# A change to a kernel

A Trainium2 kernel in Tile. Each change is traced through the code before it is run; then its result is given, and at the end why.

## The inputs

From the reference program:

~~~python
D_MODEL = 1024
BATCH = 1
SEQ = 1024
DEPTH = 1
CHUNK = 64
EPS = 1e-6
GDN_HEADS = 4
GDN_DK = 128
GDN_DV = 128
GDN_CONV = 4
ATT_HEADS = 8
ATT_DH = 64
ATT_BAND = 9
REL_CLIP = 128
D_FF = 2816
FFN_CONV = 3
KEY_A = GDN_HEADS * GDN_DK
VAL_A = GDN_HEADS * GDN_DV
WIDTH_B = ATT_HEADS * ATT_DH
IN_SIZES = (KEY_A, KEY_A, VAL_A, VAL_A, GDN_HEADS, GDN_HEADS,
            WIDTH_B, WIDTH_B, WIDTH_B, D_MODEL, D_MODEL)
IN_SPLITS = tuple(sum(IN_SIZES[:i + 1]) for i in range(len(IN_SIZES) - 1))
D_IN = sum(IN_SIZES)
CONV_A = 2 * KEY_A + VAL_A
kernel_name = "hybrid_gdn_bandattn_convffn"
_drawn_inputs = setup_inputs
def setup_inputs(seed: int = 0) -> dict:
    key = jax.random.key(seed)
    ks = jax.random.split(key, 20)
    f32 = jnp.float32
    nrm = lambda k, shape, s: jax.random.normal(k, shape, f32) * s
    gain = lambda k, shape: 1.0 + 0.02 * jax.random.normal(k, shape, f32)
    dt = jnp.exp(jax.random.uniform(ks[4], (DEPTH, GDN_HEADS), f32, np.log(1e-3), np.log(1e-1)))
    return {
        "x": nrm(ks[0], (BATCH, SEQ, D_MODEL), 1.0),
        "norm_mix_w": gain(ks[1], (DEPTH, D_MODEL)),
        "w_in": nrm(ks[2], (DEPTH, D_MODEL, D_IN), D_MODEL ** -0.5),
        "conv_qkv_w": nrm(ks[3], (DEPTH, GDN_CONV, CONV_A), GDN_CONV ** -0.5),
        "a_log": jnp.log(jax.random.uniform(ks[5], (DEPTH, GDN_HEADS), f32, 1.0, 16.0)),
        "dt_bias": dt + jnp.log(-jnp.expm1(-dt)),
        "gdn_norm_w": gain(ks[6], (DEPTH, GDN_DV)),
        "w_branch_a": nrm(ks[7], (DEPTH, VAL_A, D_MODEL), VAL_A ** -0.5),
        "w_branch_b": nrm(ks[8], (DEPTH, WIDTH_B, D_MODEL), WIDTH_B ** -0.5),
        "rel_bias": nrm(ks[9], (DEPTH, ATT_HEADS, 2 * REL_CLIP + 1), 0.5),
        "w_out": nrm(ks[10], (DEPTH, D_MODEL, D_MODEL), D_MODEL ** -0.5),
        "norm_ffn_w": gain(ks[11], (DEPTH, D_MODEL)),
        "w_up": nrm(ks[12], (DEPTH, D_MODEL, 2 * D_FF), D_MODEL ** -0.5),
        "conv_ffn_w": nrm(ks[13], (DEPTH, FFN_CONV, 2 * D_FF), FFN_CONV ** -0.5),
        "conv_ffn_b": nrm(ks[14], (DEPTH, 2 * D_FF), 0.02),
        "w_down": nrm(ks[15], (DEPTH, D_FF, D_MODEL), D_FF ** -0.5),
        "norm_final_w": gain(ks[16], (D_MODEL,)),
    }
def setup_inputs(seed=0):
    import zlib
    import numpy as np
    out = dict(_drawn_inputs(seed))
    spreads = {}
    factors = {'norm_mix_w': 4.481,
     'gdn_norm_w': 7.719,
     'norm_ffn_w': 13.458,
     'conv_ffn_b': 13.927,
     'norm_final_w': 8.202,
     'rel_bias': 3.069}
    for name, (base, spread) in spreads.items():
        noise = np.random.default_rng([zlib.crc32(name.encode()), seed]).standard_normal(out[name].shape)
        drawn = base * np.exp(spread * noise) if base else spread * noise
        out[name] = __import__('jax').numpy.asarray(drawn.astype(out[name].dtype))
    for name, factor in factors.items():
        out[name] = (out[name] * factor).astype(out[name].dtype)
    return out
~~~

## The kernel

This version passes the check below. Parts that the changes do not touch are left out, as marked.

~~~python
import itertools
import concourse.bass as bass
import concourse.tile as tile
from concourse import bass_utils, mybir
from concourse._compat import with_exitstack
from contextlib import ExitStack
F32 = mybir.dt.float32
F32R = mybir.dt.float32r
AF = mybir.ActivationFunctionType
ALU = mybir.AluOpType
AX = mybir.AxisListType
PSUM = bass.MemoryType.PSUM
DRAM = bass.MemoryType.DRAM
P = 128
D = 1024
KT = D // P
T = 1024
NT = T // P
HN = 512
CH = 64
GH = 4
AH = 8
FF = 2816
FT = FF // P
EPS = 1e-6
NEG = -1.0e30
GFILL = (1, 3, 4, 1, 0)
AFILL = (0, 0, 0)
AHEAD = 2
LEAD = 1
PRI = 4000
BAND = 640
@with_exitstack
def hybrid_kernel(ctx: ExitStack, tc: tile.TileContext, a, dbg=None):
    nc = tc.nc
    mm = nc.tensor.matmul
    dbg = dbg or {}
    def dump(name, ap):
        if name in dbg:
            nc.sync.dma_start(dbg[name], ap)
    cst = ctx.enter_context(tc.tile_pool(name="cst", bufs=1))
    wst = ctx.enter_context(tc.tile_pool(name="wst", bufs=2))
    big = ctx.enter_context(tc.tile_pool(name="big", bufs=1))
    sml = ctx.enter_context(tc.tile_pool(name="sml", bufs=8))
    stg = ctx.enter_context(tc.tile_pool(name="stg", bufs=2))
    dp = ctx.enter_context(tc.tile_pool(name="dp", bufs=1, space=DRAM))
    BH = big.tile([P, KT, T], F32R, name="BH")
    BL = big.tile([P, KT, T], F32R, name="BL")
    ident = cst.tile([P, P], F32, name="ident")
    mhalf = cst.tile([P, 16], F32, name="mhalf")
    nc.vector.memset(mhalf, -0.5)
    ones = cst.tile([P, 1], F32, name="ones")
    nc.vector.memset(ones, 1.0)
    def rsqrt(out, in_):
        n = in_.shape[-1]
        nc.gpsimd.tensor_tensor(out=out, in0=in_, in1=mhalf[:, 0:n], op=ALU.pow)
    def split(src, hi, lo, eng=None):
        nc.scalar.copy(hi, src)
        (eng or nc.gpsimd).tensor_tensor(out=lo, in0=src, in1=hi.bitcast(F32), op=ALU.subtract)
    def load_w(src):
        nk = src.shape[1]
        raw = wst.tile([P, nk, P], F32, tag="raw", name="wraw")
        nc.sync.dma_start(raw, src)
        hi = wst.tile([P, nk, P], F32R, tag="hi", name="whi")
        lo = wst.tile([P, nk, P], F32R, tag="lo", name="wlo")
        split(raw, hi, lo)
        return hi, lo
    def proj(pool, w, xh, xl, nk, halves=False):
        wh, wl = w
        ps = pool.tile([P, T], F32, tag="mm", name="psproj")
# ... lines 71 to 84 left out
    def proj_half(w, xh, xl, nk, e):
        wh, wl = w
        ps = psP.tile([P, HN], F32, tag="p", name="psph")
        s = slice(e * HN, (e + 1) * HN)
        for k in range(nk):
            mm(ps, wh[:, k, :], xh[:, k, s], start=k == 0, stop=False)
            mm(ps, wh[:, k, :], xl[:, k, s], start=False, stop=False)
            mm(ps, wl[:, k, :], xh[:, k, s], start=False, stop=k == nk - 1)
        return ps, s
    def norm_tile(t, xt, wb, pool, psum, tag):
        junk = pool.tile([P, D], F32, tag="nh", name="junk")
        ssq = sml.tile([P, 1], F32, tag="ssq", name="ssq")
        nc.scalar.activation(junk, xt, AF.Square, accum_out=ssq)
        ms = sml.tile([P, 1], F32, tag="ms", name="ms")
        nc.vector.tensor_scalar(out=ms, in0=ssq, scalar1=1.0 / D, scalar2=EPS, op0=ALU.mult, op1=ALU.add)
        rs = sml.tile([P, 1], F32, tag="rs", name="rs")
        rsqrt(rs, ms)
        ht = pool.tile([P, D], F32, tag="nh", name="ht")
        nc.vector.scalar_tensor_tensor(out=ht, in0=xt, scalar=rs, in1=wb, op0=ALU.mult, op1=ALU.mult)
        s = slice(t * P, (t + 1) * P)
        for e in range(2):
            ps = psum.tile([P, HN], F32, tag=tag, name="pst")
            for i in range(4):
                k = 4 * e + i
                nc.tensor.transpose(out=ps[:, i * P:(i + 1) * P], in_=ht[:, k * P:(k + 1) * P], identity=ident)
            pv = ps.rearrange("p (k t) -> p k t", t=P)
            ks = slice(4 * e, 4 * e + 4)
            nc.scalar.copy(BH[:, ks, s], pv)
            nc.vector.tensor_tensor(out=BL[:, ks, s], in0=pv, in1=BH.bitcast(F32)[:, ks, s], op=ALU.subtract)
    psx = ExitStack()
    psP = psx.enter_context(tc.tile_pool(name="psP", bufs=2, space=PSUM))
    psy = ExitStack()
    psa = psy.enter_context(tc.tile_pool(name="psa", bufs=3, space=PSUM))
    psc = psy.enter_context(tc.tile_pool(name="psc", bufs=3, space=PSUM))
    dO = dp.tile([GH, P, T], F32, name="dO")
    dG = dp.tile([2 * KT, P, T], F32, name="dG")
    def gate_steps(n):
        for _ in range(n):
            i = next(gates, None)
            if i is not None:
                yield from gate(i)
    def gate(i):
        w = load_w(a["w_tiles"][4 * GH + 12 + i])
        gt = stg.tile([P, T], F32, tag="gt", name="gt")
        for e in range(2):
            ps, s = proj_half(w, BH, BL, KT, e)
            nc.scalar.activation(gt[:, s], ps, AF.Tanh, scale=0.5)
            if e == 0:
                yield
        nc.sync.dma_start(dG[i], gt)
        yield
    gates = iter(range(2 * KT))
    def gate_fill(n):
        for _ in gate_steps(n):
            pass
    def weave(main, fill, n_main, n_fill, lead=0):
        done = 0
        for i, _ in enumerate(main):
            while done * n_main < (i + 1 + lead) * n_fill:
                next(fill, None)
                done += 1
        for _ in fill:
            pass
    gx = ExitStack()
    gw = gx.enter_context(tc.tile_pool(name="gw", bufs=1, reuse_waits="tile"))
    gp = gx.enter_context(tc.tile_pool(name="gp", bufs=1, reuse_waits="tile"))
    gc = gx.enter_context(tc.tile_pool(name="gc", bufs=1, reuse_waits="tile"))
    gd = gx.enter_context(tc.tile_pool(name="gd", bufs=2, space=DRAM))
    ones2 = gc.tile([P, P], F32, name="ones2")
    nc.vector.memset(ones2, 1.0)
    prm = gc.tile([P, 129], F32, name="prm")
    nc.sync.dma_start(prm, a["prm"])
    nw = prm[:, 49:57]
    ws = []
    def first_norm(e):
        s = slice(e * HN, (e + 1) * HN)
        rb = psa.tile([P, HN], F32, tag="a", name="rb")
        for i in range(4):
            xt = gp.tile([P, D], F32, tag=("Kd", "U")[i % 2], name="xt", bufs=2)
            nc.sync.dma_start(xt, a["x"][(4 * e + i) * P:(4 * e + i + 1) * P, :])
            if e == 0 and i == 0:
                nc.sync.dma_start(ident, a["consts"][:, 0:P])
            ssq = sml.tile([P, 1], F32, tag="ssq", name="ssq")
            nc.scalar.activation(xt, xt, AF.Square, accum_out=ssq)
            ms = sml.tile([P, 1], F32, tag="ms", name="ms")
            nc.vector.tensor_scalar(out=ms, in0=ssq, scalar1=1.0 / D, scalar2=EPS, op0=ALU.mult, op1=ALU.add)
            rs = sml.tile([P, 1], F32, tag="rs", name="rs")
            rsqrt(rs, ms)
            dg = gp.tile([P, P], F32, tag=("Zt", "tmp", "Z11", "B1")[i], name="dg")
            nc.vector.tensor_scalar_mul(dg, ident, rs)
            mm(rb[:, i * P:(i + 1) * P], ones2, dg, start=True, stop=True)
        if e == 0:
            ws.append(load_w(a["w_tiles"][GH]))
        for q in range(2):
            xT = gp.tile([P, 4, HN], F32, tag="WQ", name="xT", bufs=3)
            for j2 in range(2):
                k2 = 2 * q + j2
                nc.sync.dma_start(xT[:, 2 * j2:2 * j2 + 2, :],
                                  a["xT"][k2 * 256:(k2 + 1) * 256, s].rearrange("(k p) t -> p k t", p=P))
            for j in range(4):
                k = 4 * q + j
                hf = gp.tile([P, HN], F32, tag=("decb", "decT", "mb", "nL")[j], name="hf")
                nc.vector.scalar_tensor_tensor(out=hf, in0=xT[:, j, :], scalar=nw[:, k:k + 1], in1=rb,
                                               op0=ALU.mult, op1=ALU.mult)
                split(hf, BH[:, k, s], BL[:, k, s], nc.vector if j % 2 else nc.gpsimd)
    first_norm(0)
    ws.append(load_w(a["w_tiles"][0]))
    wba = prm[:, 65:129].rearrange("p (k c) -> p k c", c=8)
    wba2 = gc.tile([P, KT, 32], F32R, name="wba2")
    nc.vector.memset(wba2.bitcast(F32), 0.0)
    nc.vector.tensor_copy(wba2[:, :, 0:8], wba)
    nc.vector.tensor_tensor(out=wba2[:, :, 8:16], in0=wba, in1=wba2.bitcast(F32)[:, :, 0:8], op=ALU.subtract)
    cw = prm[:, 0:48].rearrange("p (t j) -> p t j", j=4)
    nc.vector.tensor_scalar_mul(prm[:, 0:49], prm[:, 0:49], 0.5)
    gnw = prm[:, 48:49]
# ... lines 200 to 203 left out
    first_norm(1)
    wraw, whi, wlo = (gw.tile([P, KT, P], dt, tag=tg, name="wv") for dt, tg in ((F32, "sq"), (F32R, "nKs"), (F32R, "Vs")))
    nc.sync.dma_start(wraw, a["w_tiles"][2 * GH])
    split(wraw, whi, wlo)
    ws.append((whi, wlo))
    cm = gc.tile([P, 1024], F32, name="cm")
    nc.sync.dma_start(cm, a["consts"][:, P:P + 1024])
    mle, mle_sw, mgt = cm[:, 0:128], cm[:, 128:256], cm[:, 256:384]
    chA, chB = cm[:, 384:512], cm[:, 512:640]
    mle64, mgt64 = cm[:, 640:704], cm[:, 704:768]
    E8 = cm[:, 768:1024].rearrange("p (a c) -> p a c", c=32)
    baf = gp.tile([P, T], F32, tag="zs", name="baf")
    def ba_half(e):
        s = slice(e * HN, (e + 1) * HN)
        psb = psP.tile([P, HN], F32, tag="p", name="psba")
        for k in range(KT):
            mm(psb[0:32], wba2[:, k, :], BH[:, k, s], start=k == 0, stop=False)
            mm(psb[0:32], wba2[:, k, :], BL[:, k, s], start=False, stop=k == KT - 1)
        nc.scalar.copy(baf[0:32, s], psb[0:32])
    fold = gc.tile([32, 8], F32, name="fold")
    nc.sync.dma_start(fold, a["fold"])
    def decays():
        psg = psa.tile([P, HN], F32, tag="a", name="psbat")
        for p in range(NT):
            mm(psg[:, p * 8:(p + 1) * 8], baf[0:32, p * P:(p + 1) * P], fold, start=True, stop=True)
        bav = psg[:, 0:64].rearrange("p (n c) -> p n c", c=8)
        beta = gc.tile([P, NT, GH], F32, name="beta")
        nc.scalar.activation(beta, bav[:, :, 0:GH], AF.Exp, scale=-1.0)
        nc.vector.tensor_scalar_add(beta, beta, 1.0)
        nc.vector.reciprocal(beta, beta)
        tt = gc.tile([P, NT, GH], F32, name="tt")
        nc.vector.tensor_tensor(out=tt, in0=bav[:, :, GH:8], in1=dtb.unsqueeze(1).broadcast_to([P, NT, GH]), op=ALU.add)
        mx = gc.tile([P, NT, GH], F32, name="mx")
        nc.vector.tensor_scalar_max(mx, tt, 0.0)
        na = gc.tile([P, NT, GH], F32, name="na")
        nc.vector.scalar_tensor_tensor(out=na, in0=mx, scalar=-2.0, in1=tt, op0=ALU.mult, op1=ALU.add)
        y = gc.tile([P, NT, GH], F32, name="y")
        nc.scalar.activation(y, na, AF.Exp)
        u1 = gc.tile([P, NT, GH], F32, name="u1")
        nc.vector.tensor_scalar_add(u1, y, 1.0)
        lnu = gc.tile([P, NT, GH], F32, name="lnu")
        nc.scalar.activation(lnu, u1, AF.Ln)
        dl = gc.tile([P, NT, GH], F32, name="dl")
        nc.vector.scalar_tensor_tensor(out=dl, in0=u1, scalar=-1.0, in1=y, op0=ALU.add, op1=ALU.subtract)
        ru = gc.tile([P, NT, GH], F32, name="ru")
        nc.vector.reciprocal(ru, u1)
        nc.vector.tensor_mul(dl, dl, ru)
        nc.vector.tensor_sub(lnu, lnu, dl)
        nc.vector.tensor_add(lnu, lnu, mx)
        g = gc.tile([P, NT, GH], F32, name="g")
        nc.vector.tensor_tensor(out=g, in0=lnu, in1=nea.unsqueeze(1).broadcast_to([P, NT, GH]), op=ALU.mult)
        ghi = gc.tile([P, NT, GH], F32R, name="ghi")
        glo = gc.tile([P, NT, GH], F32R, name="glo")
        split(g, ghi, glo)
        mleR = gc.tile([P, P], F32R, name="mleR")
        nc.scalar.copy(mleR, mle)
        mgtR = gc.tile([P, P], F32R, name="mgtR")
        nc.scalar.copy(mgtR, mgt)
        psd = psa.tile([P, HN], F32, tag="a", name="psdec")
        gf = g.rearrange("p n h -> p (n h)")
        for i, m in enumerate((mle, mle_sw, mgt, chA, chB)):
            mm(psd[:, i * 32:(i + 1) * 32], m, gf, start=True, stop=True)
        eg = gc.tile([P, 5, NT, GH], F32, name="eg")
        nc.scalar.activation(eg.rearrange("p f n h -> p (f n h)"), psd[:, 0:160], AF.Exp)
        dump("eg", eg.rearrange("p f n h -> p (f n h)"))
        dump("beta", beta.rearrange("p n h -> p (n h)"))
        return beta, g, ghi, glo, mleR, mgtR, eg
    ptA = []
    zts = []
    for i in range(2):
        t_ = gp.tile([P, NT, P], F32, name=f"ptA{i}")
        nc.gpsimd.memset(t_, 0.0)
        ptA.append(t_)
    for i in range(1):
        t_ = gp.tile([P, NT, P], F32, name=f"zt{i}")
        nc.gpsimd.memset(t_, 0.0)
        zts.append(t_)
    def bc3(ap, n):
        return ap.unsqueeze(2).broadcast_to([P, NT, n])
    def conv_silu(ti, out, w=None):
        w = w or load_w(a["w_tiles"][ti])
        tail = sml.tile([P, 4], F32, tag="tail", name="tail")
        for e in range(2):
            ps, s = proj_half(w, BH, BL, KT, e)
            acc = gw.tile([P, HN], F32, tag="acc", name="acc", bufs=3)
            nc.scalar.activation(acc, ps, AF.Copy, scale=cw[:, ti, 3:4])
            for j in (1, 2, 3):
                nc.vector.scalar_tensor_tensor(out=acc[:, j:HN], in0=ps[:, 0:HN - j], scalar=cw[:, ti, 3 - j:4 - j],
                                               in1=acc[:, j:HN], op0=ALU.mult, op1=ALU.add)
            if e == 0:
                nc.scalar.copy(tail, ps[:, HN - 4:HN])
            else:
                for j in (1, 2, 3):
                    nc.vector.scalar_tensor_tensor(out=acc[:, 0:j], in0=tail[:, 4 - j:4], scalar=cw[:, ti, 3 - j:4 - j],
                                                   in1=acc[:, 0:j], op0=ALU.mult, op1=ALU.add)
            th = gw.tile([P, HN], F32, tag="th", name="th", bufs=2)
            nc.scalar.activation(th, acc, AF.Tanh)
            o = out(e, s)
            if len(o.shape) == 3:
                th = th.rearrange("p (n t) -> p n t", t=P)
                acc = acc.rearrange("p (n t) -> p n t", t=P)
            nc.vector.scalar_tensor_tensor(out=o, in0=th, scalar=1.0, in1=acc, op0=ALU.add, op1=ALU.mult)
            yield
    def gdn_qkv(h, w=(None, None, None)):
        WQ = gp.tile([P, NT, 256], F32, tag="WQ", name="WQ", bufs=3)
        kf = gw.tile([P, T], F32, tag="kf", name="kf")
        vf = gw.tile([P, T], F32, tag="vf", name="vf")
        return {"h": h, "WQ": WQ, "kf": kf, "vf": vf}, [
            conv_silu(GH + h, lambda e, s: kf[:, s], w[0]),
            conv_silu(h, lambda e, s: WQ[:, 4 * e:4 * e + 4, 64:192], w[1]),
            conv_silu(2 * GH + h, lambda e, s: vf[:, s], w[2])]
    def gdn_prep(c):
        h, WQ, kf, vf = c["h"], c["WQ"], c["kf"], c["vf"]
        qv = WQ[:, :, 64:192]
        m64 = [m_.unsqueeze(1).broadcast_to([P, NT, CH]) for m_ in (mgt64, mle64)]
        gms = []
        for m_, n_ in zip(m64, ("gs", "gi")):
            gh = gp.tile([P, NT, CH], F32R, tag="gmh", name=n_ + "h")
            gl = gp.tile([P, NT, CH], F32R, tag="gml", name=n_ + "l")
            en = nc.gpsimd if n_ == "gs" else nc.vector
            en.tensor_tensor(out=gh, in0=m_, in1=bc3(ghi.bitcast(F32)[:, :, h], CH), op=ALU.mult)
            en.tensor_tensor(out=gl, in0=m_, in1=bc3(glo.bitcast(F32)[:, :, h], CH), op=ALU.mult)
            gms.append((gh.rearrange("p n j -> p (n j)"), gl.rearrange("p n j -> p (n j)")))
        nKs = gw.tile([P, NT, P], F32, tag="nKs", name="nKs")
        Kd = gp.tile([P, NT, P], F32, tag="Kd", name="Kd", bufs=2)
        Vs = gw.tile([P, NT, P], F32, tag="Vs", name="Vs")
        ssk = gp.tile([P, NT], F32, tag="ssk", name="ssk", bufs=2)
        rk = gp.tile([P, NT], F32, tag="rk", name="rk", bufs=2)
        bv = gp.tile([P, NT], F32, tag="bv", name="bv", bufs=2)
        nb = gp.tile([P, NT], F32, tag="nb", name="nb", bufs=2)
        nks = gp.tile([P, NT], F32, tag="nks", name="nks", bufs=2)
        jk = gp.tile([P, P], F32, tag="jk", name="jk")
        pks = []
        for e in range(2):
            psk = psa.tile([P, HN], F32, tag="a", name="psk")
# ... lines 339 to 355 left out
        for e in range(2):
            psv = psa.tile([P, HN], F32, tag="a", name="psv")
# ... lines 358 to 364 left out
        psd = psa.tile([P, HN], F32, tag="a", name="psd")
        mm(psd, mleR, gms[0][0], start=True, stop=False)
        mm(psd, mleR, gms[0][1], start=False, stop=True)
        decb = gp.tile([P, NT, CH], F32, tag="decb", name="decb")
        nc.scalar.activation(decb.rearrange("p n j -> p (n j)"), psd, AF.Exp)
        mb = gp.tile([P, NT, CH], F32, tag="mb", name="mb")
        nc.gpsimd.tensor_tensor(out=mb, in0=m64[0], in1=bc3(nb, CH), op=ALU.mult)
        nc.vector.tensor_mul(decb, decb, mb)
        psd2 = psa.tile([P, HN], F32, tag="a", name="psd2")
        mm(psd2, mgtR, gms[1][0], start=True, stop=False)
        mm(psd2, mgtR, gms[1][1], start=False, stop=True)
        decT = gp.tile([P, NT, CH], F32, tag="decT", name="decT")
        nc.scalar.activation(decT.rearrange("p n j -> p (n j)"), psd2, AF.Exp)
        nc.gpsimd.tensor_tensor(out=decT, in0=decT, in1=m64[1], op=ALU.mult)
        psG = psa.tile([P, HN], F32, tag="a", name="psG")
# ... lines 380 to 383 left out
        nL = gp.tile([P, NT, CH], F32, tag="nL", name="nL")
        nc.vector.tensor_tensor(out=nL, in0=psG.rearrange("p (n j) -> p n j", j=CH), in1=decb, op=ALU.mult)
        dL = gd.tile([4, NT, 32, 32], F32, tag="dL", name="dL")
# ... lines 387 to 389 left out
        Lr = gp.tile([P, 32, 32], F32, tag="Lr", name="Lr")
        nc.sync.dma_start(Lr, bass.AP(tensor=dL.tensor, offset=dL.offset, ap=[[1024, 32], [0, 4], [1, 1024]]))
        c.update(nKs=nKs, Kd=Kd, Vs=Vs, decT=decT, nL=nL, Lr=Lr)
        psQ = psa.tile([P, HN], F32, tag="a", name="psQ")
# ... lines 394 to 403 left out
    def gdn_solve(c):
        nL, Lr = c["nL"], c["Lr"]
        Zt = gp.tile([P, 8, 32], F32, tag="Zt", name="Zt")
        tmp = gp.tile([P, 8, 32], F32, tag="tmp", name="tmp")
# ... lines 408 to 413 left out
        dZ = gd.tile([4, NT, 32, 32], F32, tag="dZ", name="dZ")
# ... lines 415 to 420 left out
        Z11 = gp.tile([P, NT, 32], F32, tag="Z11", name="Z11")
        psx1 = psa.tile([P, HN], F32, tag="a", name="psB1")
        B1 = gp.tile([P, NT, 32], F32, tag="B1", name="B1")
        psx2 = psa.tile([P, HN], F32, tag="a", name="psZ21")
# ... lines 425 to 434 left out
        WQ, nKs, Vs = c["WQ"], c["nKs"], c["Vs"]
        U = gp.tile([P, NT, P], F32, tag="U", name="U", bufs=2)
        for q in range(2):
            n = slice(4 * q, 4 * q + 4)
            psW = psa.tile([P, HN], F32, tag="a", name="psW")
            for i in range(4):
                mm(psW[:, i * P:(i + 1) * P], nKs[:, 4 * q + i, :], zt[:, 4 * q + i, :], start=True, stop=True)
            w4 = psW.rearrange("p (n e i) -> p n e i", e=2, i=CH)
            for e in range(2):
                nc.scalar.copy(WQ[:, n, e * 192:e * 192 + CH], w4[:, :, e, :])
            psU = psa.tile([P, HN], F32, tag="a", name="psU")
            for i in range(4):
                mm(psU[:, i * P:(i + 1) * P], zt[:, 4 * q + i, :], Vs[:, 4 * q + i, :], start=True, stop=True)
            nc.scalar.copy(U[:, n, :], psU.rearrange("p (n d) -> p n d", d=P))
        c["U"] = U
    def gdn_chain(c):
        h, WQ, U, Kd, pt = c["h"], c["WQ"], c["U"], c["Kd"], c["pt"]
        O = gp.tile([P, NT, P], F32, tag="O", name="O")
        c["O"] = O
        S = gp.tile([P, P], F32, tag="S", name="S", bufs=3)
        nc.vector.memset(S, 0.0)
        for p in range(NT):
            for e in range(2):
                r = slice(e * CH, (e + 1) * CH)
                rx = slice((1 - e) * CH, (2 - e) * CH)
                ps = psc.tile([P, P], F32, tag="c", name="psws")
                mm(ps, WQ[:, p, e * P:(e + 1) * P], S, start=True, stop=True)
                nc.vector.tensor_add(U[r, p, :], ps[r], U[r, p, :])
                nc.scalar.activation(O[rx, p, :], ps[rx], AF.Copy, scale=eg[rx, 1, p, h:h + 1])
                ps2 = psc.tile([P, P], F32, tag="c", name="pss")
                mm(ps2, Kd[r, p, :], U[r, p, :], start=True, stop=True)
                S2 = gp.tile([P, P], F32, tag="S", name="S", bufs=3)
                nc.vector.scalar_tensor_tensor(out=S2, in0=S, scalar=eg[:, 3 + e, p, h:h + 1], in1=ps2,
                                               op0=ALU.mult, op1=ALU.add)
                S = S2
            ps3 = psc.tile([P, P], F32, tag="c", name="pso")
            mm(ps3, pt[:, p, :], U[:, p, :], start=True, stop=True)
            nc.vector.tensor_add(O[:, p, :], ps3, O[:, p, :])
            yield
    def gdn_z(c):
        h = c["h"]
        w = load_w(a["w_tiles"][3 * GH + h])
        zs = gp.tile([P, T], F32, tag="zs", name="zs")
        for e in range(2):
            ps, s = proj_half(w, BH, BL, KT, e)
            th = gw.tile([P, HN], F32, tag="th", name="zth", bufs=2)
            nc.scalar.activation(th, ps, AF.Tanh, scale=0.5)
            nc.vector.scalar_tensor_tensor(out=zs[:, s], in0=th, scalar=1.0, in1=ps, op0=ALU.add, op1=ALU.mult)
        c["zs"] = zs
    def gdn_out(c):
        h, O, zs = c["h"], c["O"], c["zs"]
        sqq = gw.tile([P, NT, P], F32, tag="sq", name="sqq")
        nc.scalar.activation(sqq, c["WQ"][:, :, 64:192], AF.Square)
        psn = psc.tile([P, 8], F32, tag="c", name="psn")
        for p in range(NT):
            mm(psn[:, p:p + 1], sqq[:, p, :], ones, start=True, stop=True)
        sx = gp.tile([P, NT], F32, tag="sx", name="sx", bufs=2)
        for e in range(2):
            nc.scalar.copy(sx[(1 - e) * CH:(2 - e) * CH], psn[e * CH:(e + 1) * CH])
        sq = gp.tile([P, NT], F32, tag="sqo", name="sqo", bufs=2)
        jk = gp.tile([P, P], F32, tag="jk", name="jk")
        for p in range(NT):
            nc.scalar.activation(jk, O[:, p, :], AF.Square, accum_out=sq[:, p:p + 1])
        nc.vector.tensor_scalar(out=sx, in0=sx, scalar1=EPS, scalar2=EPS * 128.0 * 128.0, op0=ALU.add, op1=ALU.mult)
        m = gp.tile([P, NT], F32, tag="mo", name="mo", bufs=2)
        nc.vector.tensor_add(m, sq, sx)
        nc.vector.tensor_scalar_mul(m, m, 1.0 / 128.0)
        r = gp.tile([P, NT], F32, tag="ro", name="ro", bufs=2)
        rsqrt(r, m)
        for p in range(NT):
            nc.scalar.activation(O[:, p, :], O[:, p, :], AF.Copy, scale=r[:, p:p + 1])
        oaT = stg.tile([P, T], F32, tag="gt", name="oaT")
        for q in range(2):
            ps = psc.tile([P, HN], F32, tag="c", name="psoT")
            for i in range(4):
                nc.tensor.transpose(out=ps[:, i * P:(i + 1) * P], in_=O[:, 4 * q + i, :], identity=ident)
            s = slice(q * HN, (q + 1) * HN)
            pv = ps.rearrange("p (n e t) -> p n e t", e=2, t=CH)
            zv = zs[:, s].rearrange("p (n e t) -> p n e t", e=2, t=CH)
            ov = oaT[:, s].rearrange("p (n e t) -> p n e t", e=2, t=CH)
            for e in range(2):
                nc.vector.scalar_tensor_tensor(out=ov[:, :, e, :], in0=pv[:, :, 1 - e, :], scalar=gnw[:, 0:1],
                                               in1=zv[:, :, e, :], op0=ALU.mult, op1=ALU.mult)
        nc.sync.dma_start(dO[h], oaT)
        dump(f"oaT{h}", oaT)
    c, steps = gdn_qkv(0, ws)
    cs = [c]
    for e in range(2):
# ... lines 523 to 528 left out
    for h in range(-1, GH):
        with tc.high_priority(offset=PRI):
# ... lines 531 to 536 left out
        if h >= 0:
            gdn_z(cs[h])
            with tc.high_priority(offset=PRI):
                gdn_out(cs[h])
        if h + 2 < GH:
            c, steps = gdn_qkv(h + 2)
            cs.append(c)
            for q in steps:
                for _ in q:
# ... lines 546 to 550 left out
    psS = psz.enter_context(tc.tile_pool(name="psS", bufs=2, space=PSUM, reuse_waits="tile"))
    psT = psz.enter_context(tc.tile_pool(name="psT", bufs=2, space=PSUM, reuse_waits="tile"))
    obx = ExitStack()
    obp2 = obx.enter_context(tc.tile_pool(name="obp2", bufs=1, side="right"))
    obT = obp2.tile([P, 4, T], F32, name="obT")
    ax = ExitStack()
    ap_ = ax.enter_context(tc.tile_pool(name="ap", bufs=1, reuse_waits="tile"))
    aq1 = ax.enter_context(tc.tile_pool(name="aq1", bufs=1, reuse_waits="tile"))
    aqx = ExitStack()
    aq0 = aqx.enter_context(tc.tile_pool(name="aq0", bufs=1, side="right", reuse_waits="tile"))
    PT = []
    for i in range(2):
        ph = ap_.tile([P, 6, 256], F32R, name=f"PTh{i}")
        pl = ap_.tile([P, 6, 256], F32R, name=f"PTl{i}")
        for t_ in (ph, pl):
            nc.gpsimd.memset(t_.bitcast(F32)[:, 5, 0:P], 0.0)
            nc.gpsimd.memset(t_.bitcast(F32)[:, 0, P:256], 0.0)
        PT.append((ph, pl))
    W0 = 4 * GH
    def att_qkv(pr, c):
        c["pr"] = pr
        aq = (aq0, aq1)[pr % 2]
        Q = [aq.tile([P, T], F32R, tag=f"Q{j}", name=f"Q{j}") for j in range(2)]
        Kh = [aq.tile([P, T], F32R, tag=f"Kh{j}", name=f"Kh{j}") for j in range(2)]
        Kl = aq.tile([P, T], F32R, tag="Kl", name="Kl")
        V = aq.tile([P, NT, 256], F32R, tag="V", name="V")
        Vb = V.bitcast(F32)
        vT = ap_.tile([P, T], F32, tag="vT", name="vT")
        def q_half(w, e):
            ps, s = proj_half(w, BH, BL, KT, e)
            for j in range(2):
                r = slice(j * 64, (j + 1) * 64)
                x = slice((1 - j) * 64, (2 - j) * 64)
                nc.scalar.activation(Q[j][r, s], ps[r], AF.Copy, scale=0.125)
                nc.vector.scalar_tensor_tensor(out=Q[j][x, s], in0=ps[r], scalar=0.125, in1=Q[j].bitcast(F32)[r, s],
                                               op0=ALU.mult, op1=ALU.subtract)
        def k_half(w, e):
            ps, s = proj_half(w, BH, BL, KT, e)
            for j in range(2):
                r = slice(j * 64, (j + 1) * 64)
                x = slice((1 - j) * 64, (2 - j) * 64)
                nc.scalar.copy(Kh[j][r, s], ps[r])
                nc.scalar.copy(Kh[j][x, s], ps[r])
                nc.vector.tensor_tensor(out=Kl[r, s], in0=ps[r], in1=Kh[j].bitcast(F32)[r, s], op=ALU.subtract)
        def v_half(e):
            ps = psP.tile([P, HN], F32, tag="p", name="psvt")
            for t in range(4):
                nc.tensor.transpose(out=ps[:, t * P:(t + 1) * P], in_=vT[:, (4 * e + t) * P:(4 * e + t + 1) * P],
                                    identity=ident)
            pv = ps.rearrange("p (n j d) -> p n j d", j=2, d=64)
            n = slice(4 * e, 4 * e + 4)
            for j in range(2):
                nc.scalar.copy(V[:, n, j * 192:j * 192 + 64], pv[:, :, j, :])
                nc.vector.tensor_tensor(out=V[:, n, 64 + j * 64:128 + j * 64], in0=pv[:, :, j, :],
                                        in1=Vb[:, n, j * 192:j * 192 + 64], op=ALU.subtract)
        w = load_w(a["w_tiles"][W0 + 8 + pr])
        for e in range(2):
            ps, s = proj_half(w, BH, BL, KT, e)
            nc.scalar.copy(vT[:, s], ps)
            yield
        wq = load_w(a["w_tiles"][W0 + pr])
        wk = load_w(a["w_tiles"][W0 + 4 + pr])
        c.update(Q=Q, Kh=Kh, Kl=Kl, V=V)
        q_half(wq, 0)
        yield
        v_half(0)
        k_half(wk, 0)
        yield
        v_half(1)
        q_half(wq, 1)
        yield
        k_half(wk, 1)
        yield
    def att_head(c, j):
        pr = c["pr"]
        h = 2 * pr + j
        Q, Kh, Kl, V = c["Q"][j], c["Kh"][j], c["Kl"], c["V"]
        own = slice(j * 64, (j + 1) * 64)
        bias = ap_.tile([P, BAND], F32, tag="bias", name="bias", bufs=2)
        nc.sync.dma_start(bias, a["rel"][h])
        nc.vector.memset(bias[64:128, 0:64], NEG)
        nc.vector.memset(bias[0:64, BAND - 64:BAND], NEG)
        def scores(t):
            nk = min(t + 1, 5)
            k0 = t + 1 - nk
            n = nk * P
            o = P if nk == 5 else 0
            pss = psS.tile([P, T], F32, tag="s", name="pss")
            pieces = ((0, 384), (384, 640)) if nk == 5 else ((0, max(n, 256)),)
            q = Q[:, t * P:(t + 1) * P]
            for s0, s1 in pieces:
                ks = slice(k0 * P + s0, k0 * P + s1)
                mm(pss[:, o + s0:o + s1], q, Kh[:, ks], start=True, stop=False)
            for s0, s1 in pieces:
                ks = slice(k0 * P + s0, k0 * P + s1)
                mm(pss[:, o + s0:o + s1], q[own], Kl[own, ks], start=False, stop=True)
            Sb = ap_.tile([P, BAND], F32, tag="Sb", name="Sb", bufs=4)
            st_ = sml.tile([P, 4], F32, tag="ast", name="ast")
            nc.vector.tensor_tensor_reduce(out=Sb[:, 0:n], in0=pss[:, o:o + n], in1=bias[:, BAND - n:BAND],
                                           scale=1.0, scalar=0.0, op0=ALU.add, op1=ALU.max,
                                           accum_out=st_[:, 0:1])
            nc.vector.tensor_scalar_mul(st_[:, 1:2], st_[:, 0:1], -1.0)
# ... lines 653 to 656 left out
        def weighted(t, Sb, nk, k0):
# ... lines 658 to 660 left out
            for i0 in range(0, nk, 3):
                m = min(3, nk - i0)
                psp = psT.tile([P, 384], F32, tag="t", name="psp")
# ... lines 664 to 674 left out
            pso = psT.tile([P, 256], F32, tag="t", name="pso")
# ... lines 676 to 679 left out
            cor = ap_.tile([P, 256], F32, tag="cor", name="cor")
# ... lines 681 to 685 left out
    def att_pair(c):
        todo = []
        for j in range(2):
            for sc, wt in att_head(c, j):
                todo.append((wt, sc()))
                if len(todo) > AHEAD:
                    w, x = todo.pop(0)
                    w(x)
                    yield
        for w, x in todo:
            w(x)
            yield
# ... lines 698 to 701 left out
    for pr in range(4):
        if pr == 3:
            aqx.close()
            mwa = mws.enter_context(tc.tile_pool(name="mwa", bufs=1, side="right", reuse_waits="tile"))
            oh = mwa.tile([P, 4, T], F32R, name="oh")
            ol = mwa.tile([P, 4, T], F32R, name="ol")
            for k in range(4):
                oaT = stg.tile([P, T], F32, tag="gt", name="oaT")
# ... lines 710 to 719 left out
    wo1 = wop.enter_context(tc.tile_pool(name="wo1", bufs=1, reuse_waits="tile"))
    def load_wout(k, pool):
        raw = wst.tile([P, KT, P], F32, tag="raw", name="woraw")
        nc.sync.dma_start(raw.rearrange("p k c -> p (k c)"), a["w_out"][k * P:(k + 1) * P, :])
        hi = pool.tile([P, D], F32R, name=f"woh{k}")
        lo = pool.tile([P, D], F32R, name=f"wol{k}")
        split(raw.rearrange("p k c -> p (k c)"), hi, lo, nc.vector)
        return hi, lo
    mwx = ExitStack()
    mw = mwx.enter_context(tc.tile_pool(name="mw", bufs=1, reuse_waits="tile"))
    gtp = mwx.enter_context(tc.tile_pool(name="gtp", bufs=4, reuse_waits="tile"))
    bh = mw.tile([P, 4, T], F32R, name="bh")
    bl = mw.tile([P, 4, T], F32R, name="bl")
# ... lines 733 to 735 left out
    for o in range(KT):
        wa = load_w(a["w_ba_t"][o])
        wb_ = load_w(a["w_bb_t"][o])
        for e in range(2):
            ta = gtp.tile([P, HN], F32, tag="gt", name="ta")
            nc.sync.dma_start(ta, dG[o][:, e * HN:(e + 1) * HN])
            tb = gtp.tile([P, HN], F32, tag="gt", name="tb")
# ... lines 743 to 754 left out
    wo2 = wop.enter_context(tc.tile_pool(name="wo2", bufs=1, reuse_waits="tile"))
# ... lines 756 to 758 left out
    psA = psx.enter_context(tc.tile_pool(name="psA", bufs=2, space=PSUM, reuse_waits="tile"))
    psN = psx.enter_context(tc.tile_pool(name="psN", bufs=2, space=PSUM, reuse_waits="tile"))
    xp = ctx.enter_context(tc.tile_pool(name="xp", bufs=1, side="right", reuse_waits="tile"))
    x2 = xp.tile([P, NT, D], F32, name="x2")
    with tc.tile_pool(name="n2", bufs=2, reuse_waits="tile") as n2:
        wf = n2.tile([P, D], F32, tag="wf", name="wf", bufs=1)
        nc.sync.dma_start(wf, a["norm_ffn_w"].partition_broadcast(P))
        for t in range(NT):
            nc.sync.dma_start(x2[:, t, :], a["x"][t * P:(t + 1) * P, :])
            ps = psA.tile([P, D], F32, tag="mm", name="psout")
# ... lines 769 to 781 left out
    psF = ctx.enter_context(tc.tile_pool(name="psF", bufs=4, space=PSUM, reuse_waits="tile"))
    fc = ctx.enter_context(tc.tile_pool(name="fc", bufs=1, reuse_waits="tile"))
    fw = ctx.enter_context(tc.tile_pool(name="fw", bufs=2, reuse_waits="tile"))
    cf = fc.tile([P, 2 * FT, 3], F32, name="cf")
    nc.sync.dma_start(cf, a["conv_ffn"])
    nc.vector.tensor_scalar_mul(cf[:, 0:FT, :], cf[:, 0:FT, :], 0.5)
    bf = fc.tile([P, 2 * FT], F32, name="bf")
    nc.sync.dma_start(bf, a["conv_ffn_b"])
    nc.vector.tensor_scalar_mul(bf[:, 0:FT], bf[:, 0:FT], 0.5)
    wn = fc.tile([P, D], F32, name="wn")
    nc.sync.dma_start(wn, a["norm_final_w"].partition_broadcast(P))
    def ff_conv(i):
        ps = proj(psF, load_w(a["w_up"][i]), BH, BL, KT, i % FT == 0)
        y = fw.tile([P, T], F32, tag="y", name="yf", bufs=4)
        nc.scalar.activation(y, ps, AF.Identity, scale=cf[:, i, 2:3], bias=bf[:, i:i + 1])
        for j in (1, 2):
            nc.vector.scalar_tensor_tensor(out=y[:, j:T], in0=ps[:, 0:T - j], scalar=cf[:, i, 2 - j:3 - j],
                                           in1=y[:, j:T], op0=ALU.mult, op1=ALU.add)
        return y
    def ff_act(f):
        yg = ff_conv(f)
        th = fw.tile([P, T], F32, tag="y", name="thf", bufs=4)
# ... lines 804 to 807 left out
        ah = fw.tile([P, T], F32R, tag="ah", name="ah", bufs=4)
        al = fw.tile([P, T], F32R, tag="al", name="al", bufs=4)
        split(yu, ah, al)
        raw = wst.tile([P, KT, P], F32, tag="raw", name="wdraw")
        rv = raw.rearrange("p k c -> p (k c)")
        nc.sync.dma_start(rv, a["w_down"][f * P:(f + 1) * P, :])
        wh = fw.tile([P, D], F32R, tag="wh", name="wdh", bufs=4)
        wl = fw.tile([P, D], F32R, tag="wl", name="wdl", bufs=4)
        split(rv, wh, wl)
        return ah, al, wh, wl
    def ff_down(grp, last):
        for t in range(NT):
            s = slice(t * P, (t + 1) * P)
            ps = psF.tile([P, D], F32, tag="mm", name="psd")
# ... lines 822 to 828 left out
            if last:
                jk = fw.tile([P, D], F32, tag="y", name="jkf", bufs=4)
                ssq = sml.tile([P, 1], F32, tag="ssq", name="ssqf")
                nc.scalar.activation(jk, x2[:, t, :], AF.Square, accum_out=ssq)
                ms = sml.tile([P, 1], F32, tag="ms", name="msf")
                nc.vector.tensor_scalar(out=ms, in0=ssq, scalar1=1.0 / D, scalar2=EPS, op0=ALU.mult, op1=ALU.add)
                rs = sml.tile([P, 1], F32, tag="rs", name="rsf")
                rsqrt(rs, ms)
                ot = fw.tile([P, D], F32, tag="y", name="ot", bufs=4)
                nc.vector.scalar_tensor_tensor(out=ot, in0=x2[:, t, :], scalar=rs, in1=wn, op0=ALU.mult, op1=ALU.mult)
                nc.sync.dma_start(a["out"][t * P:(t + 1) * P, :], ot)
    G = 2
# ... lines 841 to 851 left out
    def col_tiles(w):
        k, n = w.shape
        return np.ascontiguousarray(w.reshape(k // P, P, n // P, P).transpose(2, 1, 0, 3))
# ... lines 855 to 858 left out
    r["w_tiles"] = col_tiles(np.concatenate([w_in[:, :nq], w_in[:, nq + 8:]], axis=1))
# ... lines 860 to 876 left out
    same = (i[:, None] // CH) == (i[None, :] // CH)
    le = same & (i[:, None] <= i[None, :])
    gt = same & (i[:, None] > i[None, :])
# ... lines 880 to 887 left out
def kernel(**inputs):
    import concourse.bacc as bacc
    nc = bacc.Bacc("TRN2", target_bir_lowering=False, num_devices=1,
                   dynamic_dma_scratch_size=1024)
    arrays = layout(inputs)
    a = {n: nc.dram_tensor(n, v.shape, mybir.dt.from_np(v.dtype), kind="ExternalInput").ap() for n, v in arrays.items()}
    a["out"] = nc.dram_tensor("out_0_dram", (T, D), F32, kind="ExternalOutput").ap()
    with tile.TileContext(nc) as tc:
        hybrid_kernel(tc, a)
    r = bass_utils.run_bass_kernel_spmd(nc, [arrays], core_ids=[0])
    return r.results[0]["out_0_dram"].reshape(1, T, D)
~~~

## The check

Each version is built for the chip and then run in the instruction-level simulator with its race detector on. The run must end, and the outputs must be finite and agree with the reference within bounds. A version can fail by a data race, a semaphore race, a deadlock, NaN or inf, wrong values, a read of memory that it has not written, or a refusal by the build. The simulator fills memory that was never written with NaN and refuses most reads of bytes that still belong to an earlier tile. Tile gives a tile its slot at its first write; tiles of one tag take their slots in the order in which the code first writes them, while other ready work may be reordered; a deadlock over slots is found when the kernel is built.

## Change 1, to the kernel above

~~~diff
--- before.py
+++ after.py
@@ -128,7 +128,8 @@
         gt = stg.tile([P, T], F32, tag="gt", name="gt")
         for e in range(2):
             ps, s = proj_half(w, BH, BL, KT, e)
-            nc.scalar.activation(gt[:, s], ps, AF.Tanh, scale=0.5)
+            nc.vector.tensor_mul(gt[:, s], ps, rb[:, s])
+            nc.scalar.activation(gt[:, s], gt[:, s], AF.Tanh, scale=0.5)
             if e == 0:
                 yield
         nc.sync.dma_start(dG[i], gt)
@@ -155,15 +156,29 @@
     prm = gc.tile([P, 129], F32, name="prm")
     nc.sync.dma_start(prm, a["prm"])
     nw = prm[:, 49:57]
+    rb = cst.tile([P, T], F32, name="rb")
     ws = []
-    def first_norm(e):
+    def first_split(e, wk=None):
         s = slice(e * HN, (e + 1) * HN)
-        rb = psa.tile([P, HN], F32, tag="a", name="rb")
+        for q in range(2):
+            xT = gp.tile([P, 4, HN], F32, tag="WQ", name="xT", bufs=3)
+            if wk:
+                wk(q)
+            for j2 in range(2):
+                k2 = 2 * q + j2
+                nc.sync.dma_start(xT[:, 2 * j2:2 * j2 + 2, :],
+                                  a["xT"][k2 * 256:(k2 + 1) * 256, s].rearrange("(k p) t -> p k t", p=P))
+            for j in range(4):
+                k = 4 * q + j
+                nc.scalar.activation(BH[:, k, s], xT[:, j, :], AF.Copy, scale=nw[:, k:k + 1])
+                nc.vector.scalar_tensor_tensor(out=BL[:, k, s], in0=xT[:, j, :], scalar=nw[:, k:k + 1],
+                                               in1=BH.bitcast(F32)[:, k, s], op0=ALU.mult, op1=ALU.subtract)
+    def first_rms(e):
+        s = slice(e * HN, (e + 1) * HN)
+        psr = psa.tile([P, HN], F32, tag="a", name="psrb")
         for i in range(4):
             xt = gp.tile([P, D], F32, tag=("Kd", "U")[i % 2], name="xt", bufs=2)
             nc.sync.dma_start(xt, a["x"][(4 * e + i) * P:(4 * e + i + 1) * P, :])
-            if e == 0 and i == 0:
-                nc.sync.dma_start(ident, a["consts"][:, 0:P])
             ssq = sml.tile([P, 1], F32, tag="ssq", name="ssq")
             nc.scalar.activation(xt, xt, AF.Square, accum_out=ssq)
             ms = sml.tile([P, 1], F32, tag="ms", name="ms")
@@ -172,25 +187,22 @@
             rsqrt(rs, ms)
             dg = gp.tile([P, P], F32, tag=("Zt", "tmp", "Z11", "B1")[i], name="dg")
             nc.vector.tensor_scalar_mul(dg, ident, rs)
-            mm(rb[:, i * P:(i + 1) * P], ones2, dg, start=True, stop=True)
-        if e == 0:
-            ws.append(load_w(a["w_tiles"][GH]))
-        for q in range(2):
-            xT = gp.tile([P, 4, HN], F32, tag="WQ", name="xT", bufs=3)
-            for j2 in range(2):
-                k2 = 2 * q + j2
-                nc.sync.dma_start(xT[:, 2 * j2:2 * j2 + 2, :],
-                                  a["xT"][k2 * 256:(k2 + 1) * 256, s].rearrange("(k p) t -> p k t", p=P))
-            for j in range(4):
-                k = 4 * q + j
-                hf = gp.tile([P, HN], F32, tag=("decb", "decT", "mb", "nL")[j], name="hf")
-                nc.vector.scalar_tensor_tensor(out=hf, in0=xT[:, j, :], scalar=nw[:, k:k + 1], in1=rb,
-                                               op0=ALU.mult, op1=ALU.mult)
-                split(hf, BH[:, k, s], BL[:, k, s], nc.vector if j % 2 else nc.gpsimd)
-    first_norm(0)
+            mm(psr[:, i * P:(i + 1) * P], ones2, dg, start=True, stop=True)
+        nc.scalar.copy(rb[:, s], psr)
+    wraw = wst.tile([P, KT, P], F32, tag="raw", name="wraw")
+    whi = wst.tile([P, KT, P], F32R, tag="hi", name="whi")
+    wlo = wst.tile([P, KT, P], F32R, tag="lo", name="wlo")
+    def first_w(q):
+        k = slice(4 * q, 4 * q + 4)
+        nc.sync.dma_start(wraw[:, k], a["w_tiles"][GH][:, k])
+        split(wraw[:, k], whi[:, k], wlo[:, k], nc.vector)
+    first_split(0, first_w)
+    ws.append((whi, wlo))
     ws.append(load_w(a["w_tiles"][0]))
+    nc.sync.dma_start(ident, a["consts"][:, 0:P])
+    first_rms(0)
     wba = prm[:, 65:129].rearrange("p (k c) -> p k c", c=8)
-    wba2 = gc.tile([P, KT, 32], F32R, name="wba2")
+    wba2 = gp.tile([P, KT, 32], F32R, tag="mb", name="wba2")
     nc.vector.memset(wba2.bitcast(F32), 0.0)
     nc.vector.tensor_copy(wba2[:, :, 0:8], wba)
     nc.vector.tensor_tensor(out=wba2[:, :, 8:16], in0=wba, in1=wba2.bitcast(F32)[:, :, 0:8], op=ALU.subtract)
@@ -201,25 +213,28 @@
     nea = prm[:, 61:65]
     nc.scalar.activation(nea, nea, AF.Exp)
     nc.vector.tensor_scalar_mul(nea, nea, -1.0)
-    first_norm(1)
     wraw, whi, wlo = (gw.tile([P, KT, P], dt, tag=tg, name="wv") for dt, tg in ((F32, "sq"), (F32R, "nKs"), (F32R, "Vs")))
     nc.sync.dma_start(wraw, a["w_tiles"][2 * GH])
     split(wraw, whi, wlo)
     ws.append((whi, wlo))
-    cm = gc.tile([P, 1024], F32, name="cm")
-    nc.sync.dma_start(cm, a["consts"][:, P:P + 1024])
+    first_split(1)
+    first_rms(1)
+    cm = gp.tile([P, 640], F32, tag="O", name="cm")
+    nc.sync.dma_start(cm, a["consts"][:, P:P + 640])
     mle, mle_sw, mgt = cm[:, 0:128], cm[:, 128:256], cm[:, 256:384]
     chA, chB = cm[:, 384:512], cm[:, 512:640]
-    mle64, mgt64 = cm[:, 640:704], cm[:, 704:768]
-    E8 = cm[:, 768:1024].rearrange("p (a c) -> p a c", c=32)
+    cn = gc.tile([P, 384], F32, name="cn")
+    nc.sync.dma_start(cn, a["consts"][:, P + 640:P + 1024])
+    mle64, mgt64 = cn[:, 0:64], cn[:, 64:128]
+    E8 = cn[:, 128:384].rearrange("p (a c) -> p a c", c=32)
     baf = gp.tile([P, T], F32, tag="zs", name="baf")
     def ba_half(e):
         s = slice(e * HN, (e + 1) * HN)
-        psb = psP.tile([P, HN], F32, tag="p", name="psba")
+        psb = psa.tile([P, HN], F32, tag="a", name="psba")
         for k in range(KT):
             mm(psb[0:32], wba2[:, k, :], BH[:, k, s], start=k == 0, stop=False)
             mm(psb[0:32], wba2[:, k, :], BL[:, k, s], start=False, stop=k == KT - 1)
-        nc.scalar.copy(baf[0:32, s], psb[0:32])
+        nc.vector.tensor_mul(baf[0:32, s], psb[0:32], rb[0:32, s])
     fold = gc.tile([32, 8], F32, name="fold")
     nc.sync.dma_start(fold, a["fold"])
     def decays():
@@ -285,17 +300,19 @@
         tail = sml.tile([P, 4], F32, tag="tail", name="tail")
         for e in range(2):
             ps, s = proj_half(w, BH, BL, KT, e)
-            acc = gw.tile([P, HN], F32, tag="acc", name="acc", bufs=3)
-            nc.scalar.activation(acc, ps, AF.Copy, scale=cw[:, ti, 3:4])
+            u = gw.tile([P, 4 + HN], F32, tag="u", name="u", bufs=2)
+            if e == 0:
+                nc.gpsimd.memset(u[:, 0:4], 0.0)
+            else:
+                nc.gpsimd.tensor_copy(u[:, 0:4], tail)
+            nc.vector.tensor_mul(u[:, 4:], ps, rb[:, s])
+            if e == 0:
+                nc.gpsimd.tensor_copy(tail, u[:, HN:HN + 4])
+            acc = gw.tile([P, HN], F32, tag="acc", name="acc", bufs=2)
+            nc.scalar.activation(acc, u[:, 4:], AF.Copy, scale=cw[:, ti, 3:4])
             for j in (1, 2, 3):
-                nc.vector.scalar_tensor_tensor(out=acc[:, j:HN], in0=ps[:, 0:HN - j], scalar=cw[:, ti, 3 - j:4 - j],
-                                               in1=acc[:, j:HN], op0=ALU.mult, op1=ALU.add)
-            if e == 0:
-                nc.scalar.copy(tail, ps[:, HN - 4:HN])
-            else:
-                for j in (1, 2, 3):
-                    nc.vector.scalar_tensor_tensor(out=acc[:, 0:j], in0=tail[:, 4 - j:4], scalar=cw[:, ti, 3 - j:4 - j],
-                                                   in1=acc[:, 0:j], op0=ALU.mult, op1=ALU.add)
+                nc.vector.scalar_tensor_tensor(out=acc, in0=u[:, 4 - j:4 - j + HN], scalar=cw[:, ti, 3 - j:4 - j],
+                                               in1=acc, op0=ALU.mult, op1=ALU.add)
             th = gw.tile([P, HN], F32, tag="th", name="th", bufs=2)
             nc.scalar.activation(th, acc, AF.Tanh)
             o = out(e, s)
@@ -478,8 +495,9 @@
         for e in range(2):
             ps, s = proj_half(w, BH, BL, KT, e)
             th = gw.tile([P, HN], F32, tag="th", name="zth", bufs=2)
-            nc.scalar.activation(th, ps, AF.Tanh, scale=0.5)
-            nc.vector.scalar_tensor_tensor(out=zs[:, s], in0=th, scalar=1.0, in1=ps, op0=ALU.add, op1=ALU.mult)
+            nc.vector.tensor_mul(zs[:, s], ps, rb[:, s])
+            nc.scalar.activation(th, zs[:, s], AF.Tanh, scale=0.5)
+            nc.vector.scalar_tensor_tensor(out=zs[:, s], in0=th, scalar=1.0, in1=zs[:, s], op0=ALU.add, op1=ALU.mult)
         c["zs"] = zs
     def gdn_out(c):
         h, O, zs = c["h"], c["O"], c["zs"]
@@ -578,6 +596,7 @@
         vT = ap_.tile([P, T], F32, tag="vT", name="vT")
         def q_half(w, e):
             ps, s = proj_half(w, BH, BL, KT, e)
+            nc.vector.tensor_mul(ps, ps, rb[:, s])
             for j in range(2):
                 r = slice(j * 64, (j + 1) * 64)
                 x = slice((1 - j) * 64, (2 - j) * 64)
@@ -586,6 +605,7 @@
                                                op0=ALU.mult, op1=ALU.subtract)
         def k_half(w, e):
             ps, s = proj_half(w, BH, BL, KT, e)
+            nc.vector.tensor_mul(ps, ps, rb[:, s])
             for j in range(2):
                 r = slice(j * 64, (j + 1) * 64)
                 x = slice((1 - j) * 64, (2 - j) * 64)
@@ -606,7 +626,7 @@
         w = load_w(a["w_tiles"][W0 + 8 + pr])
         for e in range(2):
             ps, s = proj_half(w, BH, BL, KT, e)
-            nc.scalar.copy(vT[:, s], ps)
+            nc.vector.tensor_mul(vT[:, s], ps, rb[:, s])
             yield
         wq = load_w(a["w_tiles"][W0 + pr])
         wk = load_w(a["w_tiles"][W0 + 4 + pr])
~~~

### Trace

1. Hunks, in order.
- `gate`: DVE `tensor_mul(gt[:, s], ps, rb[:, s])`, then an in-place Tanh; tag `gt`, psP banks.
- New `rb` [P, T] in `cst`, 4096 bytes. `first_norm` becomes `first_split` (tag `WQ`, BH, BL, optional `wk`) and `first_rms` (psa bank `psr`, tags Kd/U/Zt/tmp/Z11/B1, writes `rb[:, s]`).
- The first weight is loaded in halves by `first_w`; the `ident` DMA moves; `wba2` goes to gp tag `mb`.
- `first_split(1)` and `first_rms(1)` follow the V weight. `cm` shrinks to 640 columns in gp tag `O`; the rest becomes `cn` in gc. `ba_half` uses psa and multiplies by `rb`.
- `conv_silu`: new `u` [P, 516] with 2 bufs, `acc` goes from 3 to 2 bufs, `tail` moves to gpsimd.
- `gdn_z`, `q_half`, `k_half` and the `vT` copy multiply by `rb`.

2. Is the algebra kept? Formerly hf = xT·nw·rs. Now BH+BL = xT·nw, and rs depends only on the token, which is the column of every projection output. In `first_rms`, `mm(psr[...], ones2, dg)` gives out[m, n] = Σk dg[k, n] = rs[n] on all 128 partitions. So ps[:, s]·rb[:, s] equals the former projection. BL = xT·nw − BH uses the same product, so the high/low split keeps its accuracy.

3. Is any printed projection of the first norm left unscaled? Users of BH/BL before the second norm: `gate`, `ba_half`, `conv_silu`, `gdn_z`, `q_half`, `k_half`, `vT`. Each has a multiply by `rb`. `ff_conv` uses BH after `norm_tile` rewrites it with its own rs, so it needs none. `v_half` transposes the already scaled `vT`.

4. Convolution indices. At e=0, `u[:, 0:4]` is zero and `u[:, 4:]` holds samples 0..511. The tap for j=3 reads u[1:513], so acc[0] gets u[1]=0 and acc[3] gets u[4], sample 0. `tail` takes u[512:516], samples 508..511. At e=1, u[0:4] holds those; j=1 at acc[0] reads u[3], sample 511; j=3 reads u[1], sample 509; the last trip of j=1 reads u[3:515]. These are the right neighbours, and all 516 columns are written before being read. The taps use scaled samples, which matters because each neighbour has its own rs.

5. Slots of the conv tiles. If three generators stand at their yield after e=0, do they hold `u` or `acc`? No: `o` is written before the yield, and of `tail`, `u`, `acc` and `th` only `tail` crosses it. There are three tails against 8 slots, so two slots of `u` and `acc` turn over.

6. First weight. `first_w(0)` loads wraw[:, 0:4] and splits it; `first_w(1)` does 4:8. All eight k blocks exist before `ws.append((whi, wlo))`. The later rebinding of wraw, whi, wlo comes after both calls, so the closure sees the intended tiles. Order in ws stays GH, 0, 2·GH. Tags raw/hi/lo have two slots for this and `load_w(a["w_tiles"][0])`.

7. Moved `ident`: its DMA precedes `first_rms(0)`, where `tensor_scalar_mul(dg, ident, rs)` is the first printed reader. `nw` is prm[:, 49:57]; the later halving of prm[:, 0:49] misses it, and `nea` is 61:65.

8. Every reader of `rb` needs its half. `nc.scalar.copy(rb[:, s], psr)` covers 0:512 and 512:1024, both traced before the projections start. `gate` names `rb` as a closure variable and is run later. `cst` stays open to the end, so no other tile takes these bytes during attention.

9. Tag `mb`: `wba2` is 1024 bytes against 2048 for `mb`. The decay chain needs ba_half's output before `gdn_prep` can use ghi, so wba2's PE readers precede the next `mb` write. Lines 523 to 528, with the calls, are left out.

10. Tag `O`: `cm` is 2560 bytes against 4096. Its printed readers (mle, mle_sw, mgt, chA, chB) are all in `decays`; prep uses mleR and mgtR, which live in gc. The next `O` is written in `gdn_chain`, which needs eg, made by those matmuls. cn: consts columns P+640..P+1024, mle64 at 0:64, mgt64 at 64:128, E8 at 128:384, matching the old 640/704/768 offsets. Unprinted prep and solve lines cannot be checked.

11. Do slots cycle? WQ has 3: four xT tiles, then WQ; the fourth xT waits only for the first split to be read. psa has 3 banks: psr, psba, psbat and psdec are each evacuated without needing a later one. `zs`: baf, then zs, in the code's order. `gt`: only the engine of its first write changes.

12. Legality. `tensor_mul(ps, ps, rb[:, s])` has one PSUM input and an fp32 PSUM output; the Trainium skill allows at most one PSUM tensor input on VectorE and requires 4-byte writes. gpsimd touches only `u` and `tail`, both SBUF, as it must because GpSimd has no PSUM access. The added operand pairs start in partition 0. The next matmul on that bank begins with start=True, so the DVE write into ps leaves no seed.

13. Space in bytes, with 32-byte padding. The limit is about 229376 less the 1024 scratch, about 228,200.
- GDN: BH/BL 65536, cst 4704, wst 24576, stg 8192, sml 1280 give 104288. gw: sq/nKs/Vs 12288, acc 4096, u 4160, th 4096, kf/vf 8192, 32832. gp's printed tags: 84544. gc: 5824. Sum 227488, about 700 under.
- Attention at pr 3: BH/BL 65536, obT 16384, PT 24576, vT 4096, bias 5120, Sb 10240, cor 1024, aq1 28672, oh/ol 32768, wst 24576, stg 8192, cst 4704, sml 1280: 227168, about 1,000 under.
- FFN: BH/BL/x2 98304, fw 81920, wst 24576, stg 8192, cst 4704, fc 4816, sml 1280: 223792, which leaves about 4,400.
Unseen tiles could alter these totals; the printed ones fit.

14. DVE and ACT neighbours. In `gate` and `gdn_z` the DVE product feeds ACT in place, and `gdn_z` then reads both. In `q_half` the product precedes ACT and DVE readers of ps[r]. These are tile dependencies on named buffers, which Tile turns into semaphore waits.

15. No failure follows from the printed lines. The riskiest new access is the shared `O` slot for `cm`, closed by tag `O` having a single slot, released after `cm`'s readers; the other remaining risk is the narrow SBUF margin. The forecast is a pass.

Verdict before the run: it passes the check (chance of passing: 80 in 100).

### Result

The version passed the check.

## Why change 1 passed

A near version deadlocked:

~~~text
DeadlockException: Deadlock detected!
Tile u_402 (needed by I-403, InstMemset from kernel.py::305) is waiting for a slot of tag 'u' (without tag= or offset=, a tile's tag is its name) of pool 'gw' (bufs=2); all of that tag's slots are held by u_312, u_348.
Tile tmp_1439 (needed by I-1440, InstTensorCopy from kernel.py::424) is waiting for a slot of tag 'tmp' (without tag= or offset=, a tile's tag is its name) of pool 'gp' (bufs=1); all of that tag's slots are held by tmp_717.
[cut]
~~~

From that version to this one:

~~~diff
--- before.py
+++ after.py
@@ -298,5 +298,5 @@
     def conv_silu(ti, out, w=None):
         w = w or load_w(a["w_tiles"][ti])
-        prev = None
+        tail = sml.tile([P, 4], F32, tag="tail", name="tail")
         for e in range(2):
             ps, s = proj_half(w, BH, BL, KT, e)
@@ -305,7 +305,8 @@
                 nc.gpsimd.memset(u[:, 0:4], 0.0)
             else:
-                nc.gpsimd.tensor_copy(u[:, 0:4], prev[:, HN:HN + 4])
+                nc.gpsimd.tensor_copy(u[:, 0:4], tail)
             nc.vector.tensor_mul(u[:, 4:], ps, rb[:, s])
-            prev = u
+            if e == 0:
+                nc.gpsimd.tensor_copy(tail, u[:, HN:HN + 4])
             acc = gw.tile([P, HN], F32, tag="acc", name="acc", bufs=2)
             nc.scalar.activation(acc, u[:, 4:], AF.Copy, scale=cw[:, ti, 3:4])
~~~

The place most easily broken is the two-slot tag `u` in `conv_silu`, a generator that yields after each half. The near version carried the tile over that yield: `prev = u`, then `nc.gpsimd.tensor_copy(u[:, 0:4], prev[:, HN:HN + 4])` in the second trip. Each suspended generator so kept a slot until its own second half.

`gdn_qkv` makes three such generators. The message shows u_402, needed by an InstMemset and thus a first-half tile, waiting while u_312 and u_348 hold both slots. Tiles of one tag are first written in code order, so the second-half tiles whose copies would release those two come after u_402: a cycle. That the three first halves are traced before any second half is likely; the lines that drive the first head are left out (for later heads the printed `for q in steps:` loop runs each generator to its end), but the message fits that order. The wait of tmp_1439 on tmp_717 is likely a consequence.

Here `nc.gpsimd.tensor_copy(tail, u[:, HN:HN + 4])` runs in the first trip, before the yield, so every reader of that `u` is traced before the generator stops. Of `tail`, `u`, `acc` and `th` only `tail` crosses, and `sml` has `bufs=8`, against three crossing tiles. The rule is Tile's slot order, stated with the check; the holders come from the message. The pass says nothing about the chip.

The trace in hindsight. Step 5 decided it: "only `tail` crosses it", with three tails against 8 slots, and the near version's deadlock bears this out.

Step 9 reaches a true order by a reason that does not follow, and steps 13 and 14 each hold a false statement. Step 9 says the `ghi` dependency orders things, "so wba2's PE readers precede the next `mb` write"; the `mb` write reads `m64[0]` and `nb`, not `ghi`. What orders them is the single slot of tag `mb`, released after wba2's readers.

Step 13 has "fc 4816": `cf` is 528 bytes, padded 544, `bf` 176, padded 192, `wn` 4096, so 4832; the FFN total is 223808 and the margin about 4,400. Step 14 says that in `gate` and `gdn_z` the product "feeds ACT in place"; that holds for `gate` alone, since in `gdn_z` the Tanh reads `zs` and writes `th`. The GDN and attention sums recount correctly.

The result settles that the space fits and no slot cycle remains. Steps 9, 10 and 13 leaned on left-out lines for calls and unseen tiles.

To carry over. When a generator that shares a pool tag with its siblings keeps a tile for use after a yield, count the generators that can be suspended at once, plus one slot where the resumed half writes a new tile of the tag from the kept one, against that tag's `bufs`; copying the few needed columns into a tag with enough slots before the yield frees the large tile.
